# A change to a kernel

A Trainium2 kernel in Tile. Each change is traced through the code before it is run; then its result is given, and at the end why.

## The inputs

From the reference program:

~~~python
D_MODEL = 1024
BATCH = 1
SEQ = 1024
DEPTH = 1
HEAD_DIM = 64
BLOCK = 128
A_Q_HEADS = 16
A_KV_HEADS = 2
A_GROUP = A_Q_HEADS // A_KV_HEADS
A_WINDOW = 128
B_PATTERNS = ((128, 1), (512, 4), (2048, 16))
B_HEADS_PER_GROUP = 8
B_HEADS = B_HEADS_PER_GROUP * len(B_PATTERNS)
A_Q_W = A_Q_HEADS * HEAD_DIM
A_KV_W = A_KV_HEADS * HEAD_DIM
B_W = B_HEADS * HEAD_DIM
B_OUT_W = B_HEADS_PER_GROUP * HEAD_DIM
IN_W = A_Q_W + 2 * A_KV_W + 3 * B_W + 2 * D_MODEL
D_FF = -(-8 * D_MODEL // (3 * 256)) * 256
ROPE_THETA = 10000.0
LN_EPS = 1e-5
DEEPNORM_ALPHA = (2 * DEPTH) ** 0.25
DEEPNORM_BETA = (8 * DEPTH) ** -0.25
NEG_INF = -1e30
kernel_name = "hybrid_swa_sink_dilated_gated_deepnorm_adaln"
_drawn_inputs = setup_inputs
def setup_inputs(seed: int = 0) -> dict:
    key = jax.random.key(seed)
    ks = jax.random.split(key, 20)
    f32 = jnp.float32
    nrm = lambda k, shape, scale: jax.random.normal(k, shape, f32) * scale
    x = jax.random.normal(ks[0], (BATCH, SEQ, D_MODEL), f32)
    c = jax.random.normal(ks[1], (BATCH, D_MODEL), f32)
    offset = jax.random.randint(ks[2], (BATCH, 1), 0, 1024, dtype=jnp.int32)
    positions = offset + jnp.arange(SEQ, dtype=jnp.int32)[None, :]
    return {
        "x": x,
        "c": c,
        "positions": positions,
        "w_ada": nrm(ks[3], (DEPTH, D_MODEL, 6 * D_MODEL), 0.1 * D_MODEL ** -0.5),
        "b_ada": nrm(ks[4], (DEPTH, 6 * D_MODEL), 0.01),
        "w_in": nrm(ks[5], (DEPTH, D_MODEL, IN_W), D_MODEL ** -0.5),
        "sinks": nrm(ks[6], (DEPTH, A_Q_HEADS), 1.0),
        "w_branch_a": nrm(ks[7], (DEPTH, A_Q_W, D_MODEL), A_Q_W ** -0.5),
        "w_branch_b": nrm(ks[8], (DEPTH, B_OUT_W, D_MODEL), B_OUT_W ** -0.5),
        "w_o": nrm(ks[9], (DEPTH, D_MODEL, D_MODEL), DEEPNORM_BETA * D_MODEL ** -0.5),
        "ln1_g": 1.0 + nrm(ks[10], (DEPTH, D_MODEL), 0.02),
        "ln1_b": nrm(ks[11], (DEPTH, D_MODEL), 0.02),
        "w_gate_up": nrm(ks[12], (DEPTH, D_MODEL, 2 * D_FF), D_MODEL ** -0.5),
        "w_down": nrm(ks[13], (DEPTH, D_FF, D_MODEL), DEEPNORM_BETA * D_FF ** -0.5),
        "ln2_g": 1.0 + nrm(ks[14], (DEPTH, D_MODEL), 0.02),
        "ln2_b": nrm(ks[15], (DEPTH, D_MODEL), 0.02),
    }
def setup_inputs(seed=0):
    import zlib
    import numpy as np
    out = dict(_drawn_inputs(seed))
    spreads = {}
    factors = {'b_ada': 7.675,
     'sinks': 8.0,
     'ln1_g': 2.804,
     'ln1_b': 2.72,
     'ln2_g': 2.873,
     'ln2_b': 2.865}
    for name, (base, spread) in spreads.items():
        noise = np.random.default_rng([zlib.crc32(name.encode()), seed]).standard_normal(out[name].shape)
        drawn = base * np.exp(spread * noise) if base else spread * noise
        out[name] = __import__('jax').numpy.asarray(drawn.astype(out[name].dtype))
    for name, factor in factors.items():
        out[name] = (out[name] * factor).astype(out[name].dtype)
    return out
~~~

## The kernel

This version passes the check below. Parts that the changes do not touch are left out, as marked.

~~~python
import math
from contextlib import ExitStack
import numpy as np
import concourse.bass as bass
import concourse.tile as tile
from concourse import mybir
from concourse._compat import with_exitstack
F32 = mybir.dt.float32
F32R = mybir.dt.float32r
I32 = mybir.dt.int32
AF = mybir.ActivationFunctionType
OP = mybir.AluOpType
PSUM = bass.MemoryType.PSUM
DRAM = bass.MemoryType.DRAM
P = 128
T = 1024
D = 1024
KC = D // P
HD = 64
NB = T // P
TH = T // 2
A_PAIRS = 8
B_PAIRS = 4
B_DIL = (1, 4, 16)
D_FF = 2816
NF = D_FF // P
# ... lines 27 to 34 left out
class Weights:
# ... lines 36 to 39 left out
    def add(self, src, kh, scale=None, dest=None):
        self.jobs.append((src, kh, scale, dest))
    def send(self):
        while self.sent < min(len(self.jobs) if self.limit is None else self.limit, len(self.done) + self.ahead):
            raw = self.pool.tile([P, 512], F32, name="w_raw", tag="w_raw", bufs=self.ahead)
            self.nc.sync.dma_start(raw, self.jobs[self.sent][0])
            self.raws[self.sent] = raw
# ... lines 47 to 49 left out
        if scale is not None and i not in self.scaled:
            self.nc.gpsimd.tensor_tensor(self.raws[i], self.raws[i], scale(), op=OP.mult)
            self.scaled.add(i)
    def step(self):
# ... lines 54 to 58 left out
        _, kh, _, dest = self.jobs[i]
        raw = self.raws.pop(i)
        if dest is None:
            hi, lo = [self.pool.tile([P, 512], F32R, name=s, tag=s, bufs=4) for s in ("w_hi", "w_lo")]
        else:
            hi, lo = dest()
        self.nc.scalar.activation(hi, raw, AF.Copy)
        self.nc.vector.tensor_tensor(lo, raw, hi, op=OP.subtract)
        self.done.append((hi, lo, kh))
        self.send()
    def prepare(self, pieces):
        while len(self.done) < min(self.used + pieces, len(self.jobs)):
# ... lines 71 to 78 left out
H0, H1 = slice(0, 512), slice(512, 1024)
PRODUCTS = ("b11", "b21", "t2", "t1", "t3", "b22", "t4")
class Pairs:
    def __init__(self, nc, pool, wpool, source):
        self.nc, self.pool, self.wpool, self.source = nc, pool, wpool, source
        self.raws, self.sums, self.first, self.ready = {}, {}, {}, []
# ... lines 85 to 88 left out
    def first_load(self, p):
        self.first[p] = []
        for h in (H0, H1):
            raw = self.wpool.tile([P, TH], F32, name="w_raw", tag="w_raw", bufs=3)
            self.nc.sync.dma_start(raw, self.source(p, 0)[:, h])
            self.first[p].append(raw)
    def add(self, p, step, own=None):
        r1, r2 = self.raws[p]
        tt = self.nc.gpsimd.tensor_tensor
        if step == 0:
            self.sums[p] = own or [self.pool.tile([P, TH], F32, name=n, bufs=1) for n in ("s1", "s2")]
            tt(self.sums[p][0], r2[:, H0], r2[:, H1], op=OP.add)
        elif step == 1:
            tt(self.sums[p][1], self.sums[p][0], r1[:, H0], op=OP.subtract)
        elif step == 2:
            tt(r2[:, H0], r1[:, H0], r2[:, H0], op=OP.subtract)
        else:
            tt(r1[:, H1], r1[:, H1], self.sums[p][1], op=OP.subtract)
    def weights(self, p, i):
        if self.first.get(p):
            return self.first[p].pop(0)
        r1, r2 = self.raws[p]
        return (lambda: r1[:, H0], lambda: r1[:, H1], lambda: self.sums[p][1], lambda: self.sums[p][0],
                lambda: r2[:, H0], lambda: r1[:, H1], lambda: r2[:, H1])[i]()
    def split(self, p, i):
        hi, lo = [self.wpool.tile([P, 512], F32R, name=s, tag=s, bufs=4) for s in ("w_hi", "w_lo")]
        src = self.weights(p, i)
        self.nc.scalar.activation(hi, src, AF.Copy)
        self.nc.vector.tensor_tensor(lo, src, hi, op=OP.subtract)
        self.ready.append((hi, lo))
@with_exitstack
def decoder_layer(ctx: ExitStack, tc: tile.TileContext, I, out, dbg=None):
# ... lines 121 to 123 left out
    wpool = ctx.enter_context(tc.tile_pool(name="wpool", bufs=2))
    bigu = ctx.enter_context(tc.tile_pool(name="bigu", bufs=8))
    dram = ctx.enter_context(tc.tile_pool(name="dram", bufs=1, space=DRAM))
    ctx.enter_context(tc.manual_schedule())
    c_raw = const.tile([P, KC], F32, name="c_raw")
    nc.sync.dma_start(c_raw, I["c"])
    b_pp = const.tile([P, 48], F32, name="b_pp")
    ident = const.tile([P, P], F32, name="ident")
    nc.scalar.dma_start(ident, I["k_ident"])
    ones_r = const.tile([P, P], F32R, name="ones")
    ones = ones_r.bitcast(F32)
    def split(hi, lo, src):
        nc.scalar.activation(hi, src, AF.Copy)
        nc.vector.tensor_tensor(lo, src, hi, op=OP.subtract)
# ... lines 138 to 142 left out
    def wide(name, pool, parts=((0, 0), (0, 1), (1, 0), (1, 1))):
        ts = {(s, t, k): pool.tile([P, 4, TH], F32R, name=f"{name}{s}{t}{k}", tag="big")
              for t, k in parts for s in range(2)}
        return (lambda s, t, k: ts[s, t, k // 4][:, k % 4]), ts
    u, u_t = wide("u", bigu, ((1, 0), (0, 0), (0, 1), (1, 1)))
# ... lines 148 to 150 left out
    def mac(ps, w, m, first, last):
        nc.tensor.matmul(ps, w[0], m[0], start=first, stop=False)
        nc.tensor.matmul(ps, w[0], m[1], start=False, stop=False)
        nc.tensor.matmul(ps, w[1], m[0], start=False, stop=last)
    ws = Weights(nc, wpool)
# ... lines 156 to 161 left out
    for e in (46 + lead_gate_dc, *range(EARLY, 46)):
        add_chunk(I["w_in"][e], 2, 4)
    for dc in tail_gates:
        add_chunk(I["w_in"][46 + dc], 2, 4)
    steps = [(b, dc) for b in range(3) for dc in range(KC)]
    branch_w = [I["w_branch_a"][0], I["w_branch_a"][1], I["w_branch_b"]]
    gate_pairs = ((0, 1), (2, 7), (8, 9), (10, 11), (12, 13), (14, 15))
    EARLY_PAIRS = 4
    for x, _ in gate_pairs[:EARLY_PAIRS]:
        add_chunk(I["w_in"][46 + x], 2, 4)
# ... lines 172 to 174 left out
    late, pools = {}, {"bigu": bigu}
    def pair_dest(store, key, pool, name):
        def dest():
            if key not in store:
                store[key] = [pools[pool(key)].tile([P, 2, D], F32R, name=name, tag="big"), 0]
            hl, c = store[key]
            store[key][1] += 1
            return hl[:, 0, c * 512:(c + 1) * 512], hl[:, 1, c * 512:(c + 1) * 512]
        return dest
    for eh in range(2):
        for kp in range(4):
            add_chunk(I["w_o"][eh, kp], 2, 1, lambda eh=eh: gates[2][:, eh * 512:(eh + 1) * 512],
                      pair_dest(late, kp, lambda kp: "low", "o_hl") if eh else None)
# ... lines 188 to 208 left out
    h_d = dram.tile([NF, P, T], F32, name="h_d")
    hs_d = dram.tile([NF // 2, 4, P, TH], F32, name="hs_d")
    wt2_d = dram.tile([NF // 2, 4, P, TH], F32, name="wt2_d")
# ... lines 212 to 214 left out
    with tc.tile_pool(name="pro", bufs=2) as pro:
# ... lines 216 to 219 left out
        def fetch(j):
            wa_t[j] = pro.tile([P, 2, D], F32, name="wa", bufs=4)
            xt_t[j] = pro.tile([P, T], F32, name="xt", bufs=4)
            if j == KC - 1:
                nc.sync.dma_start(xt_t[j], I["xT"][j])
            for s in range(2):
                nc.sync.dma_start(wa_t[j][:, s], I["w_ada_m"][j][:, s * D:(s + 1) * D])
            if j < KC - 1:
                nc.sync.dma_start(xt_t[j], I["xT"][j])
        HEAD = slice(0, 2 * P), slice(2 * P, T)
        def fetch_early(e, *parts):
            if e not in raw_t:
                raw_t[e] = pro.tile([P, T], F32, name="e_raw", bufs=NE)
            for c in [HEAD[x] for x in parts] or [slice(0, T)]:
                nc.sync.dma_start(raw_t[e][:, c], I["w_in"][early_src[e]][:, c])
        nc.sync.dma_start(b_pp, I["b_ada_pp"])
# ... lines 236 to 246 left out
        nc.sync.dma_start(freq, I["k_freq"])
        nc.sync.dma_start(sin_t.bitcast(I32), I["positions"].to_broadcast([P, T]))
# ... lines 249 to 254 left out
        pc = [ps_t.tile([P, TH], F32, name="pt") for _ in range(2)]
# ... lines 256 to 264 left out
        def ada_sum(j, ss=(0, 1)):
            if j == 0:
                nc.vector.tensor_scalar(b_pp[:, 8:16], b_pp[:, 8:16], 1.0, None, op0=OP.add)
                raw = pro.tile([P, 2], F32, name="mod_raw", bufs=1)
            mod_t[j] = mods[j]
            for h in range(2 if j == 0 else 1):
                c = slice(h * TH, (h + 1) * TH) if j == 0 else slice(0, D)
                for s in ss:
                    nc.vector.tensor_tensor_reduce(
                        out=wa_t[j][:, s, c], in0=wa_t[j][:, s, c], in1=c_all[:, c], scale=1.0,
                        scalar=raw[:, s:s + 1] if h else b_pp[:, 8 * s + j:8 * s + j + 1], op0=OP.mult, op1=OP.add,
                        accum_out=(raw if j == 0 and h == 0 else mod_t[j])[:, s:s + 1])
# ... lines 277 to 292 left out
        def first_macs(j):
# ... lines 294 to 301 left out
            def low(e, k):
                mms(e, k, 0, 1)
            steps = [(high, x) for x in todo] + [(low, x) for x in todo]
# ... lines 305 to 309 left out
            hh, lh, hl = (0, 0), (1, 0), (0, 1)
            if j == 0:
                for e, t, x in ([(e, 0, hh) for e in range(3)] + [(0, 0, lh), (0, 0, hl), (3, 0, hh)]
                                + [(e, 0, x) for x in (lh, hl) for e in (1, 2)] + [(e, 1, hh) for e in range(NE)]
                                + [(e, 1, lh) for e in range(3)] + [(3, 0, lh), (3, 0, hl), (3, 1, lh)]
                                + [(e, 1, hl) for e in range(NE)]):
                    one(e, t, *x)
                return
            if j == 2:
                for es, x in ((range(NE), hh), (range(2), lh), (range(NE), hl), (range(2, NE), lh)):
# ... lines 320 to 343 left out
        def early_high(j, part=None):
            if j not in early_w:
# ... lines 346 to 349 left out
                early[j] = [pool.tile([P, TH], F32, name=("pj", "s", "po", "pt")[j]) for _ in range(2)]
            c = slice(0, T) if part is None else HEAD[part]
            nc.scalar.activation(low_t["e", j][0][:, c], raw_t[j][:, c], AF.Copy)
        def early_low(j, part=None):
            c = slice(0, T) if part is None else HEAD[part]
            hi, lo = low_t["e", j]
            nc.vector.tensor_tensor(lo[:, c], raw_t[j][:, c], hi[:, c], op=OP.subtract)
# ... lines 357 to 371 left out
        for j in range(KC):
            if j + 4 < KC:
                fetch(j + 4)
            if j == 3:
                for n, t_ in (("k_mask", mask), ("k_mask_c", mask_c)):
                    nc.sync.dma_start(t_, I[n])
                nc.sync.dma_start(sinks, I["sinks"].to_broadcast([P, 16]))
# ... lines 379 to 391 left out
            if j in (4, 5):
                next(tables)
            if j == KC - 2:
                next(tables)
            if 0 < j < KC - 1:
                ada_sum(j + 1)
            if j == KC - 1:
                next(tables)
# ... lines 400 to 408 left out
        for _ in tables:
# ... lines 410 to 414 left out
    def soon(n, fn):
        later.append([n, fn])
# ... lines 417 to 422 left out
    def flush():
        while later:
            tick()
    def gemm_u(ps, w, steps=(1, 5)):
# ... lines 427 to 435 left out
    def project(e, evacuate):
        if e in early:
            ps = early.pop(e)
# ... lines 439 to 442 left out
        ps = [ps_pj.tile([P, TH], F32, name="pj") for _ in range(2)]
# ... lines 444 to 467 left out
    def q_stacks(e, r, box):
        def stack(res, h):
# ... lines 470 to 473 left out
            box.setdefault("q", []).append(q)
# ... lines 475 to 478 left out
    def k_stacks(e, r, box):
        def stack(res, h):
# ... lines 481 to 487 left out
            box.setdefault("kh", []).append(kh)
            box.setdefault("kl", []).append(kl)
# ... lines 490 to 507 left out
    def scores(un, qr):
# ... lines 509 to 512 left out
        pss = [ps_s.tile([P, 2, 2, P], F32, name="s") for _ in range(2)]
        blocks = [(i, 2 * qr + i, 0 if prev(2 * qr + i) else 1) for i in range(2)]
        for i, b, lo in blocks:
            for h in range(2):
                for n, ks in enumerate((khs, kls)):
                    nc.tensor.matmul(pss[h][:, i, lo:], box["q"][h][:, b * P:(b + 1) * P],
                                     ks[h][:, (b - 1 + lo) * P:(b + 1) * P], start=i == 0 and n == 0,
                                     stop=i == 1 and n == 1, skip_group_check=True)
        for h in range(2):
            for i, b, lo in blocks:
                nc.vector.tensor_tensor_reduce(
                    out=probs[:, h, i, lo:], in0=pss[h][:, i, lo:], in1=un["mask"][:, lo:], scale=-QS,
# ... lines 525 to 533 left out
    def slots_of(un, b0, b1):
        slots = []
        for b in range(b0, b1):
            if un["prev"](b):
                slots.append((b, b - 1))
            slots.append((b, b))
        return slots
    def turn_probs(un, qr):
        probs, half = un.pop(("probs", qr)), qr // 2
# ... lines 543 to 557 left out
    def weigh(un, half):
        slots = slots_of(un, 4 * half, 4 * half + 4)
        jobs, i = [], 0
        while i < len(slots):
            b, kb = slots[i]
            n = 2 if i + 1 < len(slots) and slots[i + 1][1] == kb else 1
            jobs.append((kb, i, n, (b - 4 * half) * P))
            i += n
        po = ps_o.tile([P, TH], F32, name="po")
        pts = un.pop(("pts", half))
# ... lines 568 to 596 left out
    def send_sums(p):
        es = sums.pop(("es", p))
# ... lines 599 to 603 left out
    def fetch_bcast(key, src):
        last = key in [(B_PAIRS - 1, g) for g in range(3)]
        wb = att.tile([P, T], F32, name="vt" if last else "wb", bufs=1)
# ... lines 607 to 609 left out
    def scale_a(p):
        o = outs.pop(p)
        nc.vector.tensor_tensor(o, o, sums.pop(p), op=OP.mult)
# ... lines 613 to 633 left out
    def combine_weights(p):
        buf = sums.pop(p)
# ... lines 636 to 646 left out
    def combine_apply(p, g):
        og, o0, r = outs[p, g], outs[p, 0], B_DIL[g]
        nc.vector.tensor_tensor(og, og, sums.pop((p, g)), op=OP.mult)
# ... lines 650 to 659 left out
    for p in range(B_PAIRS):
        for g in range(3):
            units.append({"b": (p, g), "box": {}, "prev": see_prev[g], "mask": masks[g]})
    for p in range(A_PAIRS):
        units.append({"a": p, "kv": p // 4, "box": {}, "prev": see_prev[0], "mask": mask_a,
# ... lines 665 to 667 left out
        nc.scalar.activation(dst, ps, AF.Tanh, scale=0.5)
        nc.vector.tensor_scalar(dst, dst, 0.5, 0.5, op0=OP.mult, op1=OP.add)
    def act_sigmoid(dst, ps):
        nc.scalar.activation(dst, ps, AF.Tanh, scale=0.5)
        nc.scalar.activation(dst, dst, AF.Copy, bias=0.5, scale=0.5)
    def stream():
# ... lines 674 to 689 left out
        for dc in tail_gates:
            last = dc == tail_gates[-1]
            g = att.tile([P, T], F32, name="vt" if last else "r", bufs=1)
            sigmoid = act_sigmoid if last else sigmoid_half
            yield from project(46 + dc, lambda t, ps: sigmoid(g[:, t * TH:(t + 1) * TH], ps))
            (nc.gpsimd if last else nc.sync).dma_start(ga_d[dc], g)
# ... lines 696 to 699 left out
    def pump(upto):
        while progress[0] < min(upto, total):
            next(flow)
# ... lines 703 to 706 left out
    def tasks(n, i):
        last = unit(n - 1)
        if "b" in last and i == 0:
            send_stats(last)
            if last["b"][1] == 2:
                combine_load(last["b"][0])
        parts = (combine_shares, combine_weights, lambda p: fetch_bcast((p, 0), wt_d[p, 0]))
        if "b" in last and last["b"][1] == 2 and i > (last["b"][0] == B_PAIRS - 1):
            parts[i - 1 - (last["b"][0] == B_PAIRS - 1)](last["b"][0])
        if "a" in last and i == 2:
            send_sums(last["a"])
        if "a" in last and i == 3 and last["a"] < A_PAIRS - 1:
            fetch_bcast(last["a"], wa_d[last["a"]])
        last = unit(n - 2)
        if last.get("b", (0, 0))[1] == 2:
            p = last["b"][0]
# ... lines 723 to 726 left out
        if "a" in last and i == 1 and last["a"] < A_PAIRS - 1:
            scale_a(last["a"])
# ... lines 729 to 733 left out
    def input_sums(k, c, i):
        cols = slice(c * 256, (c + 1) * 256)
        if i == 0:
            sums["x", c] = buf = att.tile([P, T], F32, name=("cst", "wb")[c], bufs=1)
            for h in range(2):
                nc.sync.dma_start(buf[:, h * TH:(h + 1) * TH].rearrange("p (t c) -> p t c", t=2),
                                  I["xT"][k + 4 * h].rearrange("p (t c) -> p t c", t=2)[:, :, cols])
# ... lines 741 to 756 left out
    gate_banks = early.pop(NE - 1)
    pump(1)
    g_early = att.tile([P, T], F32, name="cst", bufs=1)
    for t, ps in enumerate(gate_banks):
# ... lines 761 to 768 left out
        at = lambda x: pump(min(int(start + (stop - start) * (i + x) / 4), total - 1))
# ... lines 770 to 793 left out
    for _ in flow:
# ... lines 795 to 803 left out
    pools["low"] = low = ctx.enter_context(tc.tile_pool(name="low", bufs=6, reuse_waits="tile"))
    ph2b = ExitStack()
    mix = ph2b.enter_context(tc.tile_pool(name="mix", bufs=2, reuse_waits="tile"))
# ... lines 807 to 810 left out
    def send_parts(upto):
        while o_sent[0] < min(upto, len(o_src)) and len(o_raws) < 2:
            raw = mix.tile([P, T], F32, name="o_raw", bufs=2)
            nc.sync.dma_start(raw, o_src[o_sent[0]])
            o_raws.append(raw)
            o_sent[0] += 1
    last_wb = []
    def o_part(pool):
        raw = o_raws.pop(0)
        p = o_made[0]
        if p == A_PAIRS - 1:
            nc.vector.tensor_tensor(raw, raw, last_wb.pop(), op=OP.mult)
        hl = pool.tile([P, 2, T], F32R, name="o_hl", tag="big")
        split(hl[:, 0], hl[:, 1], raw)
        o_made[0] += 1
        send_parts(len(o_src))
        return hl
    def fetch_last():
# ... lines 829 to 831 left out
        last_wb.append(wb)
    shsc = misc.tile([P, 2, KC], F32, name="shsc")
    def ada_steps():
        for m in (2, 3, 4):
            acc = mix.tile([P, T], F32, name="acc", bufs=1)
            raws = {}
            for k in range(KC + 1):
                if k < KC:
                    raws[k] = mix.tile([P, T], F32, name="a_raw", bufs=2)
                    nc.sync.dma_start(raws[k], I["w_ada"][k * P:(k + 1) * P, m * D:(m + 1) * D])
# ... lines 842 to 847 left out
            if m == 2:
                gt = mix.tile([P, T], F32, name="gate2", bufs=1)
                nc.sync.dma_start(gt, I["b_ada"][:, m * D:(m + 1) * D].to_broadcast([P, D]))
                hl = [mix.tile([P, T], F32R, name="a_hl", tag="a_raw", bufs=2) for _ in range(2)]
                split(*hl, acc)
                yield
                yield
                for t in range(2):
                    s = slice(t * TH, (t + 1) * TH)
                    ps = ps_2.tile([P, TH], F32, name="p2")
                    for x in range(2):
                        nc.tensor.matmul(ps, ones_r, hl[x][:, s], start=x == 0, stop=x == 1)
# ... lines 860 to 871 left out
    B = {}
    def operand(name, pool):
        B[name] = [pool.tile([P, 4, TH], F32R, name=f"{name}{s}", tag="big") for s in ("h", "l")]
    def split_to(name, k, src, eng=None):
        hi, lo = B[name]
        nc.scalar.activation(hi[:, k], src, AF.Copy)
        (eng or nc.vector).tensor_tensor(lo[:, k], src, hi[:, k], op=OP.subtract)
    def product(pieces, ps, i, first, between=None):
        hi, lo = pieces.ready.pop(0)
        b = B[PRODUCTS[i]]
        for k in range(4):
# ... lines 883 to 885 left out
            for n, (w, m) in enumerate(((hi, b[0]), (hi, b[1]), (lo, b[0]))):
                nc.tensor.matmul(ps, w[:, c], m[:, k], start=first and k == 0 and n == 0, stop=k == 3 and n == 2,
                                 skip_group_check=True)
    gw = Pairs(nc, gp, wpool, lambda p, s: I["w_in"][46 + gate_pairs[p][s]])
    for name, t, k in (("b11", 0, 0), ("b21", 0, 1), ("b22", 1, 1)):
        B[name] = [u_t[s, t, k] for s in range(2)]
    for name in ("t2", "t1", "t3"):
        operand(name, low)
    operand("t4", bigu)
# ... lines 895 to 897 left out
    def load_sums(pool, tag, n):
        for _ in range(n):
            name, k = t_todo.pop(0)
            raw = pool.tile([P, 2, TH], F32, name="xs", tag=tag, bufs=2)
            nc.sync.dma_start(raw, t_d[T_AT[name], k:k + 2].rearrange("k p c -> p k c"))
            t_raw.append((name, slice(k, k + 2), raw))
    def next_sums(n):
        for _ in range(n):
            if t_raw:
                split_to(*t_raw.pop(0))
    def piece():
        ws.step()
        gw.ready.append(ws.done[ws.used][:2])
        ws.used += 1
    load_sums(mix, "o_raw", 2)
    load_sums(mix, "a_raw", 2)
    acc, gated = {}, {}
    done, stored = [], []
    def after():
# ... lines 917 to 919 left out
        for tile, x, t, tanh in done:
# ... lines 921 to 923 left out
            stored.append(lambda tile=tile, x=x, t=t: nc.sync.dma_start(ga_d[x][:, t * TH:(t + 1) * TH], tile))
        done.clear()
    def early_gate(p):
        gated[p] = mix.tile([P, TH], F32, name="gy", tag="half", bufs=4)
        nc.scalar.activation(gated[p], acc[p][0], AF.Copy)
        nc.vector.tensor_tensor(gated[p], gated[p], acc[p].pop(1), op=OP.add)
        done.append((gated[p], gate_pairs[p][0], 0, True))
    jobs = [(p, i) for p in range(len(gate_pairs)) for i in range(2 if p < EARLY_PAIRS else 0, 7)]
    prepared = [0]
    def prepare(upto):
        while prepared[0] < min(upto, len(jobs)):
# ... lines 935 to 937 left out
            gw.split(p, i)
            prepared[0] += 1
    for _ in range(ws.used, len(ws.done)):
        gw.ready.append(ws.done[ws.used][:2])
        ws.used += 1
    for n in range(2 * EARLY_PAIRS):
        p, i = divmod(n, 2)
        acc.setdefault(p, []).append(ps_2.tile([P, TH], F32, name="p2"))
        product(gw, acc[p][i], i, True)
        while len(gw.ready) < min(3, 2 * EARLY_PAIRS - 1 - n):
# ... lines 948 to 963 left out
    def gate_pair(p, i, x, ps, g):
        first, second = gate_pairs[p]
# ... lines 966 to 968 left out
        elif i == 1:
            nc.vector.tensor_tensor(g["c11"], g["c11"], x, op=OP.add)
            done.append((g["c11"], first, 0, True))
        elif i == 2:
            g["gt"] = mix.tile([P, T], F32, name="gt", bufs=2)
            nc.scalar.activation(g["gt"][:, H0], x, AF.Copy)
        elif i == 3:
            g["sx"] = gp.tile([P, T], F32, name="sx", bufs=1)
            nc.scalar.activation(g["sx"][:, H0], x, AF.Copy)
        elif i == 4:
            nc.scalar.activation(g["sx"][:, H1], x, AF.Copy)
            nc.gpsimd.tensor_tensor(g["sx"][:, H1], g["sx"][:, H1], g["sx"][:, H0], op=OP.add)
        elif i == 5:
            nc.vector.tensor_tensor(g["gt"][:, H0], g["gt"][:, H0], x, op=OP.add)
            done.append((g["sx"][:, H1], second, 1, True))
            done.append((g["gt"][:, H0], first, 1, True))
        else:
            nc.scalar.activation(g["gt"][:, H1], x, AF.Tanh, scale=0.5)
            done.append((g["gt"][:, H1], second, 0, False))
    parts = []
    n = 0
    for p in range(len(gate_pairs)):
        ps = dict(zip("ab", acc[p])) if p in acc else {}
        g, last = {}, p == len(gate_pairs) - 1
        for i in range(7):
# ... lines 994 to 1005 left out
            if i in (2, 3, 4) and not last:
# ... lines 1007 to 1009 left out
            if last:
# ... lines 1011 to 1014 left out
                if 2 <= i < 6:
                    parts.append(o_part(bigu))
                if i >= 4:
                    ws.step()
            elif p and i in (1, 2, 4, 6) or (p == 1 and i == 3):
                next(ada, None)
# ... lines 1021 to 1024 left out
    merged = [zp.tile([P, 4, T], F32, name="zt", tag="zt") for _ in range(2)]
# ... lines 1026 to 1042 left out
    def split_merged(dcs):
        for dc in dcs:
            for t in range(2):
                split(mg(0, t, dc), mg(1, t, dc), mrg(dc, t))
# ... lines 1047 to 1049 left out
    for i, (b, dc) in enumerate(steps):
# ... lines 1051 to 1053 left out
        ps = [ps_2.tile([P, TH], F32, name="p2") for _ in range(2)]
# ... lines 1055 to 1065 left out
        if (b == 0 and 2 <= dc < 6) or (b == 1 and dc in (3, 5)):
            following.append(o_part(low))
        if b == 1 and dc == KC - 1:
            following += [o_part(low) for _ in range(2)]
# ... lines 1070 to 1073 left out
        next(ada, None)
        fetch_gate(i + 1)
        if i == 2 * KC + 1:
            mg, _ = wide("m", bigu)
# ... lines 1078 to 1080 left out
    for _ in ada:
        pass
    B.clear()
    def norm_params(n):
        gb = misc.tile([P, 2, D], F32, name="gb", tag="gb")
        for i, s in enumerate("gb"):
            nc.sync.dma_start(gb[:, i], I[f"ln{n}_{s}"].to_broadcast([P, D]))
# ... lines 1088 to 1093 left out
    def moments(tb):
        mv = misc.tile([P, 2], F32, name="bmv", bufs=3)
        nc.vector.bn_aggr(mv, bst.pop(tb))
# ... lines 1097 to 1109 left out
    def norm_shared(tb, gb, dst):
        z = zrow(tb)
        mv, rs = moments(tb)
        yield
        nc.vector.reciprocal(rs[:, 0:1], rs[:, 0:1])
        nc.vector.scalar_tensor_tensor(rs[:, 1:2], mv[:, 0:1], -1.0, rs[:, 0:1], op0=OP.mult, op1=OP.mult)
        nc.scalar.activation(z, z, AF.Identity, bias=rs[:, 1:2], scale=rs[:, 0:1])
        yield
        nc.vector.tensor_tensor(z, z, gb[:, 0], op=OP.mult)
        nc.vector.tensor_tensor(z, z, gb[:, 1], op=OP.add)
        nc.sync.dma_start(dst[tb * P:(tb + 1) * P], z)
    zt = [zp.tile([P, 4, T], F32, name="zt", tag="zt") for _ in range(2)]
# ... lines 1122 to 1127 left out
    def fetch_x(tb, eh, pool):
        xr_t[tb, eh] = pool.tile([P, 512], F32, name="xr", tag="half" if eh == 0 else "r", bufs=XB[eh])
        nc.sync.dma_start(xr_t[tb, eh], I["x"][tb * P:(tb + 1) * P, eh * 512:(eh + 1) * 512])
    def fetch_pair(tb, tag):
        pair = mix.tile([P, T], F32, name="xr2", tag=tag, bufs=2)
        for i in range(2):
            xr_t[tb + i, 0] = pair[:, i * 512:(i + 1) * 512]
            nc.sync.dma_start(xr_t[tb + i, 0], I["x"][(tb + i) * P:(tb + i + 1) * P, :512])
    def residual(ps, tb, eh):
        nc.vector.scalar_tensor_tensor(zrow(tb)[:, eh * 512:(eh + 1) * 512], xr_t.pop((tb, eh)), ALPHA, ps,
                                       op0=OP.mult, op1=OP.add)
    banks = [ps_2.tile([P, TH], F32, name="p2") for _ in range(NB)]
# ... lines 1140 to 1153 left out
    w_late = [ws.take(2) for _ in range(4)]
    ps2x.close()
    ph2b.close()
    gx = ctx.enter_context(tc.tile_pool(name="gx", bufs=2, side="right", reuse_waits="tile"))
# ... lines 1158 to 1162 left out
    nc.sync.dma_start(lnpp.rearrange("p a b -> p (a b)"), I["ln1_pp"])
# ... lines 1164 to 1182 left out
    raw11 = low.tile([P, 4, TH], F32, name="raw11", tag="big")
    raw21 = x2p.tile([P, 4, TH], F32, name="raw21")
    def early_input(dc):
        name, raw, k = ("b11", raw11, dc) if dc < 4 else ("b21", raw21, dc - 4)
        if name not in B:
            operand(name, bigu)
        turned(raw[:, k], 0, dc)
        split_to(name, k, raw[:, k], nc.gpsimd)
    gu = Pairs(nc, gx, wpool, lambda p, s: I["w_gate_up"][s * NF + p])
# ... lines 1192 to 1196 left out
    for tb in range(NB):
        half_stats(tb, 0)
        ps = ps_f.tile([P, TH], F32, name="pf")
        for k in range(KC):
            mac(ps, m_blk(k, tb), w_late[k // 2](k % 2), k == 0, k == KC - 1)
            if k in INPUT_AT.get(tb, ()):
                early_input(next(input_dc))
# ... lines 1204 to 1208 left out
        if tb in (1, 2):
            gu.load(tb - 1)
            for step in range(3):
                gu.add(tb - 1, step, [spare[:, 1], gx.tile([P, TH], F32, name="s3", bufs=1)] if tb == 2 and step == 0 else None)
        if tb in (3, 4):
            gu.split(tb - 3, 0)
            gu.split(tb - 3, 1)
# ... lines 1216 to 1219 left out
    for name, pool in (("t2", bigu), ("t1", bigu), ("t3", low), ("b22", low)):
        operand(name, pool)
    raw_t2 = low.tile([P, 4, TH], F32, name="raw_t2", tag="big")
# ... lines 1223 to 1231 left out
    def late_rest(name, ks=range(4)):
        if name not in B:
            operand(name, low)
# ... lines 1235 to 1237 left out
    def early_gate(p):
        gated[p] = spare[:, 0] if p == 1 else wpool.tile([P, TH], F32, name="w_raw", tag="w_raw", bufs=3)
        nc.scalar.activation(gated[p], acc[p][0], AF.Copy)
        nc.vector.tensor_tensor(gated[p], gated[p], acc[p].pop(1), op=OP.add)
    opening = [(p, i) for p in range(EARLY_PAIRS) for i in range(2)] + [(0, 2), (0, 3), (0, 4)]
    for n, (p, i) in enumerate(opening[:-3]):
        acc.setdefault(p, []).append(ps_f.tile([P, TH], F32, name="pf"))
# ... lines 1245 to 1248 left out
        if n:
            gu.split(*opening[n + 3])
# ... lines 1251 to 1261 left out
    jobs = [(p, i) for p in range(NF) for i in range(2 if p < EARLY_PAIRS else 0, 7)]
    prepared = [3]
    def g_prepare(upto):
        while prepared[0] < min(upto, len(jobs)):
# ... lines 1266 to 1268 left out
            gu.split(p, i)
            prepared[0] += 1
    def last_ada():
        acc5 = misc.tile([P, T], F32, name="gate5", bufs=1)
        for k in range(KC):
            raw = ev.tile([P, T], F32, name="a_raw", bufs=1)
            nc.scalar.dma_start(raw, I["w_ada"][k * P:(k + 1) * P, 5 * D:])
            yield
            yield
            yield
            if k == 0:
                nc.vector.tensor_scalar(acc5, raw, c_act[:, 0:1], None, op0=OP.mult)
            else:
                nc.vector.scalar_tensor_tensor(acc5, raw, c_act[:, k:k + 1], acc5, op0=OP.mult, op1=OP.add)
            yield
        hl = [ev.tile([P, T], F32R, name=n, tag=n, bufs=1) for n in ("a_raw", "a_lo")]
        split(*hl, acc5)
        yield
        nc.sync.dma_start(acc5, I["b_ada"][:, 5 * D:].to_broadcast([P, D]))
        yield
        for t in range(2):
            s = slice(t * TH, (t + 1) * TH)
            ps = ps_x.tile([P, TH], F32, name="px")
            for x in range(2):
                nc.tensor.matmul(ps, ones_r, hl[x][:, s], start=x == 0, stop=x == 1)
            nc.vector.tensor_tensor(acc5[:, s], ps, acc5[:, s], op=OP.add)
        nc.vector.tensor_scalar(acc5, acc5, 1.0, None, op0=OP.add)
        gates[5] = acc5
    ada = last_ada()
    NP = NF // 2
    ORDER = (0, 1, 2, 3, 5, 4, 6)
    sets = [(kind, j) for kind in "wh" for j in range(NP)]
    def sum_set(kind, j, x, y):
        queue = nc.gpsimd if (kind, j) == ("h", NP - 1) else nc.scalar
        for i, halves in enumerate((x, y)):
            f = 2 * j + i
            src = I["w_down"][f * P:(f + 1) * P, :] if kind == "w" else h_d[f]
            for t in range(2):
                queue.dma_start(halves[t], src[:, t * TH:(t + 1) * TH])
        for _ in range(5):
            yield
        (x0, x1), (y0, y1) = x, y
        tt = nc.vector.tensor_tensor
        while not granted():
            yield
        if kind == "w":
            tt(x0, x1, x0, op=OP.subtract)
            tt(x1, y1, x1, op=OP.subtract)
            yield
            while not granted():
                yield
            tt(y1, y1, x0, op=OP.subtract)
            tt(y0, y0, y1, op=OP.subtract)
        else:
            tt(y1, x1, y1, op=OP.add)
            tt(x1, x0, x1, op=OP.subtract)
            yield
            while not granted():
                yield
            tt(x0, y1, x0, op=OP.subtract)
            tt(y0, y0, x0, op=OP.subtract)
        yield
        yield
        for i, tile in enumerate((x0, x1, y0, y1)):
            nc.sync.dma_start((wt2_d if kind == "w" else hs_d)[j, i], tile)
        for _ in range(5):
            yield
    lanes, slot = [None] * 3, [False]
    def granted():
        free, slot[0] = slot[0], False
        return free
    def lane_tiles(lane):
        if lane == 0:
            tiles = [wpool.tile([P, TH], F32, name="w_raw", tag="w_raw", bufs=3) for _ in range(3)]
            tiles.append(gx.tile([P, TH], F32, name="s3", bufs=1))
            return tiles[:2], tiles[2:]
        if lane == 1:
            tiles = [ev.tile([P, T], F32, name=n, tag=n, bufs=1) for n in ("a_raw", "a_lo")]
        else:
            gb = misc.tile([P, 2, D], F32, name="gb", tag="gb")
            tiles = [gb[:, 0], gb[:, 1]]
        return [[x[:, H0], x[:, H1]] for x in tiles]
    def sums_ahead(p, i):
        slot[0] = p == NF or i in (0, 5, 6)
# ... lines 1353 to 1399 stand in the diff
        ps = dict(zip("ab", acc.pop(p))) if p in acc else {}
        if p == 1:
            x2_ctx.close()
            ev = ctx.enter_context(tc.tile_pool(name="ev", bufs=1, side="right", reuse_waits="tile"))
        s, g = {}, [None, None]
        def kept(name):
            if p:
                return ev.tile([P, TH], F32, name=name, bufs=4 if name == "g" else 1)
            return x2p.tile([P, TH], F32, name="r", tag="r", bufs=6)
        for i in range(7):
            if (p, i) in jobs:
                g_prepare(n + 3)
            if (p, i) == (0, 5):
                early_gate(3)
            bank = "abacaca"[i]
            if bank not in ps and (p, i) in jobs:
                ps[bank] = ps_f.tile([P, TH], F32, name="pf")
            if (p, i) in jobs:
                product(gu, ps[bank], i, i in (0, 1, 3))
                n += 1
            x = ps.get(bank)
            if i in (0, 2):
                g[i // 2] = gated.get(p) if i == 0 else None
                if not g[i // 2]:
                    g[i // 2] = kept("g")
                    nc.scalar.activation(g[i // 2], x, AF.Copy)
            if (p, i) == (0, 2):
                g_prepare(4)
                late_rest("t4")
            if i in (3, 4):
                s[i] = kept(f"c{i}")
                nc.scalar.activation(s[i], x, AF.Copy)
            if i in (1, 5):
                t = i // 5
                if t or p not in gated:
                    nc.vector.tensor_tensor(g[t], g[t], x, op=OP.add)
                if t or p:
                    nc.scalar.activation(g[t], g[t], AF.Silu)
            if i == 4:
                nc.gpsimd.tensor_tensor(s[4], s[4], s[3], op=OP.add)
            if i == 6:
                nc.vector.tensor_tensor(g[0], g[0], x, op=OP.mult)
                nc.vector.tensor_tensor(g[1], g[1], s[4], op=OP.mult)
                for t in range(2):
                    nc.sync.dma_start(h_d[p][:, t * TH:(t + 1) * TH], g[t])
            if (p, i) == (0, 4):
                nc.scalar.activation(g[0], g[0], AF.Silu)
            if p + 1 < NF:
                if i == 5 and p + 2 < NF:
                    gu.load(p + 2)
                if i in (2, 3, 4) and p:
                    gu.add(p + 1, i - 2)
            else:
                if i == 0:
                    dn_load(2)
                if i >= 3:
                    dn_prepare(2 * i - 4, 4)
            sums_ahead(p, i)
# ... lines 1458 to 1466 stand in the diff
        tmp = ev.tile([P, TH], F32, name="g", bufs=4)
        nc.vector.tensor_tensor(tmp, ps, gates[5][:, es], op=OP.mult)
        nc.vector.scalar_tensor_tensor(z, z, ALPHA if first else 1.0, tmp, op0=OP.mult, op1=OP.add)
# ... lines 1470 to 1476 stand in the diff
        bst[tb] = st8[:, tb * 12:(tb + 1) * 12].rearrange("p (a b) -> p a b", a=2)
    bank_a = [ps_f.tile([P, TH], F32, name="pf") for _ in range(4)]
    bank, norms = None, []
    def norm_steps():
        norms[:] = [x for x in norms if next(x, "end") != "end"]
    for n, i in enumerate(ORDER[:-1]):
        if i in (1, 3):
            bank = [(ps_f, ps_x)[t // 2].tile([P, TH], F32, name=("pf", "px")[t // 2]) for t in range(4)]
        ps = bank if i % 2 else bank_a
        tb0, eh, first = {0: (0, 0, True), 1: (0, 0, False), 2: (0, 1, True), 3: (4, 1, True), 4: (4, 1, False),
                          5: (0, 1, False)}[i]
# ... lines 1488 to 1497 stand in the diff
            if (n, j) == (4, 9):
                gb2 = norm_params(2)
            if i == 4 and j in (2, 4, 6):
                norms.append(norm_shared(j // 2 - 1, gb2, out))
                norm_steps()
        for t in range(4):
            for j in range(shared, NP):
                dn_mac(ps[t], n * NP + j, t, i in (0, 1, 3) and j == 0, j == NP - 1)
            dn_add(tb0 + t, eh, ps[t], first)
# ... lines 1507 to 1527 stand in the diff
def _layout(a):
    x = a["x"][0]
    w_in = a["w_in"][0]
    half = np.arange(HD // 2)
    perm = np.concatenate([half[:16], half[:16] + 32, half[16:], half[16:] + 32])
    def rot(w):
        return w.reshape(D, -1, HD)[:, :, perm].reshape(D, -1)
    qa, ka, va, qb, kb, vb, ga, gb = np.split(w_in, np.cumsum([1024, 128, 128, 1536, 1536, 1536, 1024]), axis=1)
    cols = []
    for p in range(B_PAIRS):
        for g in range(3):
            c = slice(g * 512 + p * P, g * 512 + (p + 1) * P)
            cols += [rot(kb[:, c]), vb[:, c], rot(qb[:, c])]
    cols += [rot(qa[:, :P]), va, rot(ka), rot(qa[:, P:]), ga, gb]
    wa = a["w_ada"][0]
    wb = a["w_branch_a"][0]
    i = np.arange(P)[:, None]
    j = np.arange(P)[None, :]
    cur, strict, incl = i >= j, j > i, j >= i
    bias = lambda m: np.where(m, 0.0, NEG).astype(np.float32)
    lane = np.arange(P) % HD
    fi = 16 * (lane // 32) + lane % 16
    freq = np.stack([(10000.0 ** (-fi / 32.0)), np.where(lane % 32 < 16, -1.0, 1.0),
                     np.full(P, np.pi / 2)], 1).astype(np.float32)
    f = np.ascontiguousarray
    return {
        "x": x,
        "xT": f(x.T.reshape(KC, P, T)),
        "c": f(a["c"][0].reshape(KC, P).T),
        "positions": a["positions"],
        "w_ada_m": f(wa[:, :2 * D].reshape(D, 2, KC, P).transpose(2, 3, 1, 0).reshape(KC, P, 2 * D)),
        "w_ada": wa,
        "b_ada": a["b_ada"],
        "b_ada_pp": f(a["b_ada"][0].reshape(48, P).T),
        "w_in": _chunks(np.concatenate(cols, axis=1), KC),
        "sinks": a["sinks"],
        "w_branch_a": f(np.stack([_chunks(wb[:512], 4), _chunks(wb[512:], 4)])),
        "w_branch_b": _chunks(a["w_branch_b"][0], 4),
        "w_o": f(a["w_o"][0].reshape(4, 2, P, 2, 512).transpose(3, 0, 2, 1, 4).reshape(2, 4, P, 1024)),
        "ln1_g": a["ln1_g"], "ln1_b": a["ln1_b"],
        "ln1_pp": f(np.concatenate([a["ln1_g"][0].reshape(KC, P).T, a["ln1_b"][0].reshape(KC, P).T], axis=1)),
        "w_gate_up": _chunks(a["w_gate_up"][0], KC),
        "w_down": a["w_down"][0],
        "ln2_g": a["ln2_g"], "ln2_b": a["ln2_b"],
        "k_ident": np.eye(P, dtype=np.float32),
        "k_mask": f(np.stack([bias(strict), bias(incl), bias(cur)], 1)),
        "k_mask_c": bias(cur & (i // 64 == j // 64)),
        "k_freq": f(freq),
    }
def kernel(**inputs):
    import concourse.bacc as bacc
    from concourse.bass_utils import run_bass_kernel_spmd
    arrays = _layout({k: np.asarray(v) for k, v in inputs.items()})
    nc = bacc.Bacc("TRN2", target_bir_lowering=False, num_devices=1, dynamic_dma_scratch_size=2048)
    feed, aps = {}, {}
    for name, a in arrays.items():
        a = np.ascontiguousarray(a)
        feed[f"in_{name}"] = a
        aps[name] = nc.dram_tensor(f"in_{name}", a.shape, mybir.dt.from_np(a.dtype), kind="ExternalInput").ap()
    out = nc.dram_tensor("out", (T, D), F32, kind="ExternalOutput").ap()
    with tile.TileContext(nc) as tc:
        decoder_layer(tc, aps, out)
    r = run_bass_kernel_spmd(nc, [feed], core_ids=[0])
    return r.results[0]["out"].reshape(1, T, D)
~~~

## The check

Each version is built for the chip and then run in the instruction-level simulator with its race detector on. The run must end, and the outputs must be finite and agree with the reference within bounds. A version can fail by a data race, a semaphore race, a deadlock, NaN or inf, wrong values, a read of memory that it has not written, or a refusal by the build. The simulator fills memory that was never written with NaN and refuses most reads of bytes that still belong to an earlier tile. Tile gives a tile its slot at its first write; tiles of one tag take their slots in the order in which the code first writes them, while other ready work may be reordered; a deadlock over slots is found when the kernel is built. The race detector takes semaphore waits and drains, with what follows from them, as order. Queue order serves between TensorE's matmuls and transposes, except in the row-tile case below; on another engine it does not order a compute instruction's write after an earlier compute instruction's read, whatever the distance. It also counts as data races, when nothing orders them, two engines on one PSUM bank and 32-partition quadrant, reads included; two matmuls from different row tiles of one tiling mode into one bank and quadrant; and two Pool instructions in which different Q7 cores both read or both write the same 16 partitions, the cores being counted from each operand's start partition. A wait on an engine's compute instruction covers its earlier compute instructions. Most reads of SBUF or PSUM bytes last written under another tensor's name are refused, padding included.

## Change 1, to the kernel above

~~~diff
--- before.py
+++ after.py
@@ -1353,47 +1353,48 @@
         for lane, first in enumerate(((4, 0), (8, 0), (4, 3))):
             if lanes[lane] and next(lanes[lane], "end") == "end":
                 lanes[lane] = None
-            if (not lanes[lane] and (p, i) > first and p < (20, NF + 1, 19)[lane] and sets
+            if (not lanes[lane] and (p, i) > first and p < (21, NF + 1, 19)[lane] and sets
                     and (sets[0][0] == "w" or 2 * sets[0][1] + 1 < p - (p < NF and i < 3))):
                 lanes[lane] = sum_set(*sets.pop(0), *lane_tiles(lane))
                 next(lanes[lane])
-    dn_raw, dn_op = {}, {}
+    dn_raw, dn_op, loaded = {}, {}, [0]
     DN = 7 * NP
+    raw_places = ["r2", "r1"] * 2
+    def raw_place(u):
+        if u == 12:
+            raw_places[:0] = ["w_hi", "w_lo"] * 2
+        if u == 36:
+            raw_places[:0] = ["a_raw", "a_lo"]
+        place = raw_places.pop(0)
+        raw_places.append(place)
+        if place[0] == "w":
+            return [wpool.tile([P, 512], F32, name="dnw", tag=place, bufs=4) for _ in range(2)]
+        pool, bufs = (gx, 2) if place[0] == "r" else (ev, 1)
+        raw = pool.tile([P, 2, TH], F32, name="dn", tag=place, bufs=bufs)
+        return [raw[:, 0], raw[:, 1], raw]
     def dn_load(upto):
-        while len(dn_raw) < min(upto, DN):
-            u = len(dn_raw)
+        while loaded[0] < min(upto, DN):
+            u = loaded[0]
+            loaded[0] += 1
             i, j = ORDER[u // NP], u % NP
-            raw = gx.tile([P, 2, TH], F32, name="dn", tag="r1" if u % 2 else "r2", bufs=2)
-            dn_raw[u] = raw
+            raw = dn_raw[u] = raw_place(u)
             f = 2 * j + (i in (1, 5, 6))
             rows = slice(f * P, (f + 1) * P)
-            nc.sync.dma_start(raw[:, 0], {0: h_d[f][:, H0], 1: h_d[f][:, H0], 2: hs_d[j, 0], 3: hs_d[j, 3], 4: hs_d[j, 1],
+            nc.sync.dma_start(raw[0], {0: h_d[f][:, H0], 1: h_d[f][:, H0], 2: hs_d[j, 0], 3: hs_d[j, 3], 4: hs_d[j, 1],
                                           5: hs_d[j, 2], 6: h_d[f][:, H1]}[i])
-            nc.sync.dma_start(raw[:, 1], {0: I["w_down"][rows, H0], 1: I["w_down"][rows, H0], 2: wt2_d[j, 3], 3: wt2_d[j, 0],
+            nc.sync.dma_start(raw[1], {0: I["w_down"][rows, H0], 1: I["w_down"][rows, H0], 2: wt2_d[j, 3], 3: wt2_d[j, 0],
                                           4: wt2_d[j, 1], 5: I["w_down"][rows, H1], 6: wt2_d[j, 2]}[i])
-    places = ["bigu"] * 8 + ["low"] * 6 + ["w"] * 2
-    def dn_place(u):
-        if u == 33:
-            places.insert(0, "a")
-        place = places.pop(0)
-        places.append(place)
-        if place == "w":
-            hi, lo = [[wpool.tile([P, 512], F32R, name=s, tag=s, bufs=4) for _ in range(2)] for s in ("w_hi", "w_lo")]
-            for i in range(2):
-                split(hi[i], lo[i], dn_raw[u][:, i])
-            return hi, lo
-        if place == "a":
-            hl = [ev.tile([P, 2, TH], F32R, name=n, tag=n, bufs=1) for n in ("a_raw", "a_lo")]
-        else:
-            op = pools[place].tile([P, 2, 2, TH], F32R, name="dn", tag="big")
-            hl = [op[:, x] for x in range(2)]
-        split(*hl, dn_raw[u])
-        return [[x[:, i] for i in range(2)] for x in hl]
     def dn_prepare(upto, ahead):
         while len(dn_op) < min(upto, DN):
             u = len(dn_op)
             dn_load(u + 1)
-            dn_op[u] = dn_place(u)
+            op = dn_op[u] = pools["bigu" if u % 14 < 8 else "low"].tile([P, 2, 2, TH], F32R, name="dn", tag="big")
+            raw = dn_raw.pop(u)
+            if len(raw) == 3:
+                split(op[:, 0], op[:, 1], raw[2])
+            else:
+                for i in range(2):
+                    split(op[:, 0, i], op[:, 1, i], raw[i])
             dn_load(u + 1 + ahead)
     n = 0
     for p in range(NF):
@@ -1458,9 +1459,7 @@
             if p > 1:
                 next(ada, None)
     gb1 = norm_params(1)
-    GAINS = {(0, 3): (0, 0), (0, 5): (1, 0), (0, 7): (2, 0), (0, 9): (3, 0), (1, 5): (0, 1), (1, 7): (1, 1),
-             (2, 3): (2, 1), (2, 5): (3, 1), (2, 7): (4, 1), (2, 9): (5, 1), (3, 3): (6, 1), (3, 5): (7, 1),
-             (4, 2): (4, 0), (4, 4): (5, 0), (4, 6): (6, 0), (4, 8): (7, 0)}
+    GAINS = {(n, (2 if n == 3 else 3) + t * (1 if n == 3 else 2)): (t + n // 2 * 4, (n + 1) // 2 % 2) for n in range(4) for t in range(4)}
     def dn_add(tb, eh, ps, first):
         es = slice(eh * 512, (eh + 1) * 512)
         z = zrow(tb)[:, es]
@@ -1470,7 +1469,7 @@
     def dn_mac(ps, u, t, first, last):
         op, c = dn_op[u], slice(t * P, (t + 1) * P)
         for n, (x, y) in enumerate(((0, 0), (0, 1), (1, 0))):
-            nc.tensor.matmul(ps, op[x][0][:, c], op[y][1], start=first and n == 0, stop=last and n == 2,
+            nc.tensor.matmul(ps, op[:, x, 0, c], op[:, y, 1], start=first and n == 0, stop=last and n == 2,
                              skip_group_check=True)
     st8 = gx.tile([P, TH], F32, name="s3", bufs=1)
     for tb in range(NB):
@@ -1488,10 +1487,10 @@
         shared = NP - 3 if i in (3, 4) else NP
         for j in range(shared):
             u = n * NP + j
-            dn_prepare(u + (12 if u < 3 else 14 if u < 22 else 15), 4)
+            dn_prepare(u + 13, 9)
             for t in range(4):
                 dn_mac(ps[t], u, t, i in (0, 1, 3) and j == 0, j == NP - 1)
-            sums_ahead(NF, 1)
+            sums_ahead(NF, u)
             norm_steps()
             if (n, j) in GAINS:
                 gain(*GAINS[n, j], gb1)
@@ -1507,21 +1506,25 @@
             if not first:
                 half_stats(tb0 + t, eh)
             if shared < NP:
-                dn_prepare(n * NP + shared + 15 + t, 4)
+                dn_prepare(n * NP + 21 + min(t, 1), 9)
                 norm_steps()
-    norms.append(norm_shared(3, gb2, out))
+                if (i, t) == (4, 0):
+                    norms.append(norm_shared(3, gb2, out))
     for t in range(4):
         for j in range(NP):
             dn_mac(bank_a[t], 6 * NP + j, t, False, j == NP - 1)
-        for _ in range(3):
+        if t in (0, 3):
             norm_steps()
         dn_add(4 + t, 0, bank_a[t], True)
         half_stats(4 + t, 0)
         if t == 3:
             norm_quick(7, gb2, out)
         else:
-            norms.append(norm_shared(4 + t, gb2, out))
+            x = norm_shared(4 + t, gb2, out)
+            next(x)
+            next(x)
             norm_steps()
+            norms.append(x)
 def _chunks(w, kc):
     n = w.shape[1] // P
     return np.ascontiguousarray(w.reshape(kc, P, n, P).transpose(2, 1, 0, 3).reshape(n, P, kc * P))
~~~

### Trace

1. The diff, hunk by hunk.
 - Lane 0 of `sums_ahead` may start while `p < 21` instead of 20 (tags `w_raw` ×3, `s3`).
 - The raw loads for the down phase gain slots. `raw_place` rotates `r2`/`r1`, from u=12 also `w_hi`/`w_lo` (four buffers each, two per raw), and from u=36 also `a_raw`/`a_lo`.
 - `dn_load` counts with `loaded[0]`. `dn_place` goes, and operands are always `big` tiles: 8 in bigu and 6 in low.
 - `GAINS` is rewritten, and `dn_mac` indexes `op[:, x, 0, c]`.
 - The trips call `dn_prepare(u + 13, 9)` and `sums_ahead(NF, u)`.
 - The tail prepares to `n * NP + 21 + min(t, 1)`, and the last norms are stepped differently.

2. Operand shapes. `op` is `[P, 2, 2, TH]`: index 1 is hi/lo, index 2 is h/w. Three-entry raws split `raw[2]`, a `[P, 2, TH]`, into `op[:, 0]` and `op[:, 1]`. Two-entry raws split `[P, 512]` into `op[:, 0, i]`. The old form was `hl[x][:, i]`, read as `op[x][0][:, c]` and `op[x][1]`; the new reads are the same halves. ACT and DVE write SBUF, and PE reads F32R that ACT or DVE wrote. Slot sizes are unchanged: 2 KiB for `w_hi`, 4 KiB for `a_raw`. No space grows.

3. Operand slots, 14 in all. Trip u prepares through index u+12, which takes the slot of u-2, whose matmuls are already emitted. In the tail with `shared = 8`, the trips reach n·11+19. At t=0 index n·11+20 takes the slot of n·11+6, and at t=1 index +21 takes that of +7. Both have been used for all four t. Index +22 would take +8, still needed until t=3, and `min(t, 1)` stops before it. For n=5 the limit 55+22 is 77 = DN, so 66..76 are ready for the last loop. The prologue (`dn_prepare(2 * i - 4, 4)`, i=3..6) prepares 8 operands into bigu, as the old first eight places did.

4. Raw slots. Can a load wait for a split that itself waits on that load? The prologue ends with 8 prepared and indices to 11 loaded. In iteration u', after the split of u', `dn_load(u + 1 + ahead)` loads index u'+9. From u=12 the cycle is `w_hi, w_lo, w_hi, w_lo, r2, r1, r2, r1`, eight long, so index 20 takes the slot of 12, issued in iteration 11, before split 12 is emitted. For indices 17..35 the load is thus one raw ahead of the split that frees it. From 36 the cycle is ten, and index 38 takes the slot of 28 in iteration 29, after its split.

5. Following that: split u'+1 needs its own raw, issued earlier on sync, and an operand slot freed by matmuls already emitted. None of these lies behind the blocked load. Sync work between (a sums store, in trips 0..14) is not needed by any ACT or DVE work before that split. The load waits on another engine only, and tiles of one raw tag keep their first-write order. So no cycle forms. The same form already stands at (21, 3): index 2 goes into the `r2` of pair 21 although the split of (21, 6), reading `r2[:, H1]`, comes from `g_prepare(n + 3)` at i=4. This costs waiting, not deadlock.

6. Are all `hs_d` written before they are loaded? Trip u loads through index u+21, so `hs_d[j, 0]` (index 22+j) is loaded at trip 1+j. The lanes must be run by hand. A set started at call s asks for a grant from s+5. Its second grant at c gives the store at c+2 and the end at c+7. Grants come at i = 0, 5, 6, one per call, lower lane first.
 - w0 starts at (4,1) in lane 0, w1 at (4,4) in lane 2, w5 at (8,1) in lane 1, and w10 at (11,6) in lane 0.
 - h0 starts at (12,6) in lane 1, h4 at (15,6) in lane 0, h6 at (17,0) in lane 2, and h7 at (17,6) in lane 0, which ends at (19,6).
 - h8 starts at (18,6) in lane 1: grants (19,5), (19,6), store (20,1), end (20,6).
 - h9 needs `19 < p - (i < 3)`, so (20,3). Lane 0 is free and 20 < 21, so it starts there: grants (21,5), (21,6), store at trip 1.
 - h10 needs 21 < p, so trip 0 in lane 1: grants at trips 5 and 6, store at trip 8.

7. Comparison: index 31 (h9) is loaded at trip 10, against its store at trip 1. Index 32 (h10) is loaded at trip 11, against its store at trip 8. Earlier sets store before the down phase. `wt2_d` is complete long before. `h_d[21]` is stored at (21,6), and index 21 is loaded at trip 0. Every DRAM read follows its write in the code, under the same tensor.

8. Tag handovers. `a_raw` is taken by index 36 at trip 15 and `a_lo` by 37 at trip 16; lane 1's last access is the trip 8 store. `s3` in lane 0 is last read by the trip 1 store. `st8` takes that slot at its first write, the `half_stats` after n=1, past trip 21. `w_hi`/`w_lo` serve `gu.split`, whose products all end before trip 0. Lane 2 keeps its bound of 19 and ends at (20,0), before `norm_params(1)` takes `gb`.

9. `sums_ahead(NF, u)`: with p = NF the second argument affects neither `slot[0]`, nor the set condition, nor `(p, i) > first`. It is equivalent to 1.

10. `GAINS`. n=0, j=3,5,7,9 gives tb 0–3, eh 0. n=1 gives tb 0–3, eh 1, since (1+1)//2%2 = 1. n=2 gives tb 4–7, eh 1, since 3//2%2 = 1. n=3, j=2..5 gives tb 4–7, eh 0, since 4//2%2 = 0. These are sixteen distinct halves. First additions: (0–3, 0) after n=0, (0–3, 1) after n=2, (4–7, 1) after n=3, (4–7, 0) at the end. Each gain precedes its addition, and j ≤ 5 fits `shared = 8`. `gb2` is fetched at (4, 9), after the last use of `gb1` here. The body of `gain` is left out.

11. Norms. In n=5, tb 2 starts at j=6, steps at j=7 and finishes at t=0. tb 3 is appended at t=0, when its statistics are complete from n=4, and takes its three segments at t=1, 2, 3. In the last loop, t=0 takes two segments of tb 4, t=1 finishes tb 4, t=2 finishes tb 5, and t=3's `norm_steps()` finishes tb 6. `norm_quick(7, gb2, out)` does the last. All eight rows are stored once, and `bmv` with three buffers is enough.

12. Weighing. PSUM banks are unchanged, and ordering for the new DMA writes comes from Tile's tracked reads and releases. The riskiest new access is the load at 17..35 that precedes the freeing split; it closes because `split(op[:, 0, i], op[:, 1, i], raw[i])` depends only on earlier loads and matmuls. The next riskiest, `hs_d[10]`, closes by trip 8 before trip 11. The forecast is a pass; what remains is how the builder treats the one-ahead load and the left-out lines.

Verdict before the run: it passes the check (chance of passing: 85 in 100).

### Result

The version passed the check. It also gave the right result on a Trainium2 chip.

## Why change 1 passed

A near version deadlocked:

~~~text
DeadlockException: Deadlock detected!
Tile dn_14263 (needed by I-14264, InstDMACopy from kernel.py::1383) is waiting for a slot of tag 'a_raw' of pool 'ev' (bufs=1); all of that tag's slots are held by a_raw_14254.
If the tiles on a line above must be live at the same time, raise bufs= for their tag or give some of them another tag.
  line 1591, in kernel: with tile.TileContext(nc) as tc:
~~~

From that version to this one:

~~~diff
--- before.py
+++ after.py
@@ -1354,5 +1354,5 @@
             if lanes[lane] and next(lanes[lane], "end") == "end":
                 lanes[lane] = None
-            if (not lanes[lane] and (p, i) > first and p < (20, NF + 1, 19)[lane] and sets
+            if (not lanes[lane] and (p, i) > first and p < (21, NF + 1, 19)[lane] and sets
                     and (sets[0][0] == "w" or 2 * sets[0][1] + 1 < p - (p < NF and i < 3))):
                 lanes[lane] = sum_set(*sets.pop(0), *lane_tiles(lane))
@@ -1364,5 +1364,5 @@
         if u == 12:
             raw_places[:0] = ["w_hi", "w_lo"] * 2
-        if u == 28:
+        if u == 36:
             raw_places[:0] = ["a_raw", "a_lo"]
         place = raw_places.pop(0)
@@ -1491,5 +1491,5 @@
             for t in range(4):
                 dn_mac(ps[t], u, t, i in (0, 1, 3) and j == 0, j == NP - 1)
-            sums_ahead(NF, 1)
+            sums_ahead(NF, u)
             norm_steps()
             if (n, j) in GAINS:
~~~

The easiest break is the reuse of lane 1's `a_raw`/`a_lo` as raw places. `if u == 36:` guards it. Iteration u' loads up to index u'+9, and trip u prepares up to u+12, so index 36 is loaded at trip 15. `(21, NF + 1, 19)[lane]` lets h9 start in lane 0 at (20,3), so h10 takes lane 1 at trip 0, is granted at trips 5 and 6, and stores at trip 8.

In the near version h9 must wait for lane 1 until (20,6). It ends at trip 6, where h10 takes `a_raw`, with grants at 11 and 12 and the store at 14. With `u == 28`, index 28 is loaded at trip 7. That sync load waits for h10's slot, while the releasing stores stand later on the same sync queue: a cycle. The message prints both parties, `dn_14263` waiting and `a_raw_14254` holding; that the holder is h10 is likely.

Not run: with 21 and 28 the cycle remains (load 7, store 8). With 20 and 36 the slot is free (14 before 15), but index 32 reads `hs_d` at trip 11, before that store. The rule comes from the message and the code's order.

The trace in hindsight. The forecast was right. Step 8 decided it with the handover that the near version broke: "`a_raw` is taken by index 36 at trip 15", against the trip 8 store. Steps 6 and 7 supply that store and the `hs_d[10]` margin, 8 before 11; the recount of the sets agrees. Step 12 ranks the load at 17..35 as riskiest; that load was harmless, and the pass settles it together with the doubt about how the builder treats it. Step 10 leaves the body of `gain` unseen.

To carry over. When prefetched loads move into a slot that a running staged job also uses, count the trip of the first load against the trip of the job's last store on the same queue. Recount it for every change of lane bound or prefetch depth.
